# A change to a kernel

A Trainium2 kernel in Tile. Each change is traced through the code before it is run; then its result is given, and at the end why.

## The inputs

From the reference program:

~~~python
D_MODEL = 1024
BATCH = 1
SEQ = 256
DEPTH = 2
CTX_LEN = 256
GRID_W = 64
EPS = 1e-6
BR_WIDTH = D_MODEL // 2
N_BRANCH = 3
DA_SUB = 64
DA_VDIM = 2 * DA_SUB
DA_HEADS = BR_WIDTH // DA_VDIM
DA_QK = DA_HEADS * 2 * DA_SUB
BLOCK_Q = 128
ROPE_BASE = 10000.0
ROPE_NF = DA_SUB // 4
HY_WIDTH = BR_WIDTH
HY_SHORT = 3
HY_BANDS = 16
HY_EMB = 1 + 2 * HY_BANDS
HY_HIDDEN = 64
HY_TARGET = 1e-2
HY_FAST_DECAY = 0.3
HY_SLOW_DECAY = 1.5
HY_MIN_DECAY = math.log(HY_TARGET) / HY_SLOW_DECAY
HY_MAX_DECAY = math.log(HY_TARGET) / HY_FAST_DECAY
GM_WIDTH = BR_WIDTH
GM_GROUPS = 8
GM_CHUNK = 128
COL_K = 0
COL_V = COL_K + DA_QK
COL_Q = COL_V + BR_WIDTH
COL_GA = COL_Q + DA_QK
COL_HY = COL_GA + BR_WIDTH
COL_GB = COL_HY + 3 * HY_WIDTH
COL_GM = COL_GB + BR_WIDTH
COL_GC = COL_GM + 2 * GM_WIDTH
COL_MG = COL_GC + BR_WIDTH
COL_END = COL_MG + N_BRANCH * D_MODEL
N_HEADS = 16
HEAD_DIM = 64
ATTN_DIM = N_HEADS * HEAD_DIM
ROT_DIM = HEAD_DIM // 4
ROPE_THETA = 500000.0
D_FF = 2816
def setup_inputs(seed=0):
    out = dict(first_inputs(seed))
    for name, value in second_inputs(seed + 1).items():
        if name != "x":
            out[name + "_2"] = value
    return out
def setup_inputs(seed=0):
    import zlib
    import numpy as np
    out = dict(_drawn_inputs(seed))
    spreads = {}
    factors = {'da_lambda': 5.81,
     'da_subln': 4.72,
     'hy_short_b': 3.471,
     'gm_ln_g': 8.0,
     'gm_ln_b': 8.0,
     'gm_bs': 2.708,
     'ffn1_norm_2': 5.003,
     'mix_norm_2': 7.568,
     'ffn2_norm_2': 5.536,
     'kv_norm_2': 8.0,
     'final_norm_2': 2.722}
    for name, (base, spread) in spreads.items():
        noise = np.random.default_rng([zlib.crc32(name.encode()), seed]).standard_normal(out[name].shape)
        drawn = base * np.exp(spread * noise) if base else spread * noise
        out[name] = __import__('jax').numpy.asarray(drawn.astype(out[name].dtype))
    for name, factor in factors.items():
        out[name] = (out[name] * factor).astype(out[name].dtype)
    return out
~~~

## The kernel

This version passes the check below. Parts that the changes do not touch are left out, as marked.

~~~python
import math
from contextlib import ExitStack, nullcontext
import numpy as np
import concourse.bass as bass
import concourse.tile as tile
from concourse import mybir
from concourse.masks import make_identity
from concourse._compat import with_exitstack
F32 = mybir.dt.float32
F32R = mybir.dt.float32r
AF = mybir.ActivationFunctionType
OP = mybir.AluOpType
AX = mybir.AxisListType
# ... lines 14 to 20 stand in the diff
    return ap.bitcast(F32)
@with_exitstack
def model(ctx: ExitStack, tc: tile.TileContext, I, COL, out, dump=None):
    nc = tc.nc
    PE, ACT, DVE, POOL, SP = nc.tensor, nc.scalar, nc.vector, nc.gpsimd, nc.sync
    dump = dump or (lambda name, ap: None)
    keep = ctx.enter_context(tc.tile_pool(name="keep", bufs=1))
    wp = ctx.enter_context(tc.tile_pool(name="weights", bufs=1))
    psA = ctx.enter_context(tc.tile_pool(name="psA", bufs=4, space=bass.MemoryType.PSUM))
    psB = ctx.enter_context(tc.tile_pool(name="psB", bufs=1, space=bass.MemoryType.PSUM))
    def bank(shape=(128, 512), tag="aux"):
        return psB.tile(list(shape), F32, name=tag, tag=tag, bufs=2 if tag == "aux" else 1)
    def mbank():
        return psA.tile([128, 512], F32, name="mm", tag="mm")
    bg, owed = [], [0.0]
    def step():
        try:
            owed[0] += next(bg[0])
        except StopIteration:
            bg.pop(0)
    def tick(ns):
        owed[0] = max(owed[0] - ns, 0.0) if bg else 0.0
        if bg and owed[0] == 0.0:
            step()
# ... lines 45 to 48 left out
    ident = keep.tile([128, 128], F32, name="ident")
# ... lines 50 to 52 left out
    def col(name, l=None, n=None):
        o, w = COL[name if l is None else f"{name}{l}"]
        return cols[:, o:o + w] if n is None else cols[:, o + n:o + n + 1]
    mhalf = keep.tile([128, 8], F32, name="mhalf")
# ... lines 57 to 60 left out
    def w2(shape=(128, 512)):
        return pool.tile(list(shape), F32, name="w2", tag="w2", bufs=4)
    def pm(shape=(128, 512)):
        return pool.tile(list(shape), F32, name="pm", tag="pm", bufs=3)
    def sqd(shape=(128, 256)):
        return pool.tile(list(shape), F32, name="sqd", tag="sqd", bufs=2)
    def small(w=1, tag="small"):
        return pool.tile([128, w], F32, name=tag, tag=tag, bufs=8)
    def slot(tag, shape, dt=F32):
# ... lines 70 to 82 stand in the diff
        return raw
    def wload(W, k0, kbn, c0, n):
        raw = rawload(W, k0, kbn, c0, n)
        got = []
        for s in range(0, kbn, 2):
            m = min(2, kbn - s)
            if hlalloc:
                hi, lo = hlalloc.pop(0)
            else:
                hi = wp.tile([128, 2, 512], F32R, name="hi", tag="hi", bufs=4)
                lo = wp.tile([128, 2, 512], F32R, name="lo", tag="lo", bufs=4)
            with tc.high_priority():
# ... lines 95 to 104 stand in the diff
        def go(t, half):
            for kb, hi, lo in half:
                xh, xl = xs_[t](kb)
# ... lines 108 to 114 stand in the diff
            if k0 + 4 < KB and (KB - k0 - 4) >= 2 * tmajor:
                for half in halves:
                    for t in range(len(xs_)):
                        go(t, half)
                halves = []
        cut = len(halves) - tmajor
        for half in halves[:cut]:
            for t in range(len(xs_)):
                go(t, half)
        for t in range(len(xs_)):
            for half in halves[cut:]:
                go(t, half)
            with tc.high_priority():
                evac(t, ps[t][:, :n])
    def linT(W, KB, c0, nb, movs, T, evac, mid=None):
# ... lines 130 to 156 stand in the diff
        last_mm[0] = PE.matmul(o, lhsT=wl, rhs=xh, start=False, stop=stop, skip_group_check=skip)
    def transpose4(src, tag="tr"):
        ps = bank(tag=tag)
        for i, s in enumerate(src):
            PE.transpose(ps[:, i * 128:(i + 1) * 128], s, ident)
        return ps[:, :len(src) * 128].rearrange("p (a b) -> p a b", b=128)
# ... lines 163 to 173 left out
    def unit_tok(h, t):
        hi, lo = halves_of(h)
# ... lines 176 to 178 left out
    def unit_dst(h, t, q):
        hi, lo = halves_of(h)
        c = slice(t * 128, (t + 1) * 128)
        return hi[:, 4 * q:4 * q + 4, c], lo[:, 4 * q:4 * q + 4, c]
    def first():
        xin = I["x"][0].rearrange("(j p) d -> p j d", p=128)
        cin = I["ctx"][0].rearrange("(j p) d -> p j d", p=128)
        xs = xtile()
# ... lines 187 to 192 stand in the diff
        POOL.memset(cfull, 0.0)
        cc = col("c")
        th = small(16)
        ACT.activation(th, cc, AF.Tanh, scale=0.5)
        sc_ = small(16)
        DVE.scalar_tensor_tensor(sc_, th, 1.0, cc, op0=OP.add, op1=OP.mult)
# ... lines 199 to 204 stand in the diff
                for k0 in (0, 4):
                    if full is not False:
                        raw = full.pop(0) if isinstance(full, list) else rawload(I["ada_w"][l], k0, 4, j * 512, 512)
                        quad = [(k0 + i, raw[:, i, :]) for i in range(4)]
                    else:
                        quad = []
                        for i, tag in enumerate(("hi", "lo")):
                            raw = wp.tile([128, 2, 512], F32, name=tag, tag=tag, bufs=4)
                            kk = k0 + 2 * i
                            SP.dma_start(raw, I["ada_w"][l][kk * 128:(kk + 2) * 128, j * 512:(j + 1) * 512]
# ... lines 215 to 231 stand in the diff
                        if j >= 2:
                            g = col("norm_pre", l)[:, (j % 2) * 4:(j % 2) * 4 + 4]
                            DVE.scalar_tensor_tensor(d, d, 1.0, g.unsqueeze(2).to_broadcast([128, 4, 2]),
                                                     op0=OP.add, op1=OP.mult)
                else:
                    rows = w2()
                    POOL.memset(rows, 0.0)
                    for u in range(2):
                        SP.dma_start(rows[2 * u:2 * u + 1, :], I["ada_b"][l:l + 1, j * 512:(j + 1) * 512])
# ... lines 241 to 251 stand in the diff
            DVE.tensor_scalar(n, a, 0.15915494309189535, M, op0=OP.mult, op1=OP.add)
            DVE.tensor_scalar(n, n, -M, None, op0=OP.add)
            for c_ in (6.28125, 0.0019350051879882812, 3.019916050561733e-07):
                DVE.scalar_tensor_tensor(a, n, -c_, a, op0=OP.mult, op1=OP.add)
            DVE.tensor_scalar(a, a, 3.1415925, -3.1415925, op0=OP.min, op1=OP.max)
            ACT.activation(a, a, AF.Sin)
        def hyena_filter(l):
            after = nullcontext if l else lambda: tc.issue_after(last_mm[0].ins)
# ... lines 260 to 281 left out
            A = [pool.tile([128, 2, 512], F32R, name=n, tag=n) for n in ("wh", "wl")]
            B = [st([128, 2, 512]), st([128, 2, 512])]
            fs = [wk[:, 2, :], room[:, 0, :]]
            for tb in range(2):
# ... lines 286 to 299 left out
                DVE.tensor_tensor(h[0], h[0], h[1], op=OP.add)
            yield 2 * GAP
            pk = bank((128, 4, 2), "po")
            with after():
                for tb, h2 in enumerate((wk[:, 0, :], room[:, 1, :])):
# ... lines 305 to 315 stand in the diff
                POOL.dma_start(Fh, I["Fh"])
                POOL.dma_start(Fl, I["Fl"])
            yield 2 * GAP
            Ksp = slot(("s2", "s1")[l], [128, 4, 512])
            K256 = pool.tile([128, 512], F32, name="K256", tag="K256")
            for i in range(4):
                D = A if i < 2 else B
# ... lines 323 to 337 left out
            D, G = st([128, 2, 512]), st([128, 2, 4, 128])
# ... lines 339 to 342 left out
        def norm_rstd(src, xn):
            s2 = small(2)
            for q in range(2):
                ACT.activation(xn[q], src[:, q * 512:(q + 1) * 512], AF.Square, scale=1.0 / 32, accum_out=s2[:, q:q + 1])
            return rsqrt(s2[:, 0:1], s2[:, 1:2], EPS, "rstdb")
        def normT(src):
            xn = [pm(), pm()]
            r = norm_rstd(src, xn)
            for q in range(2):
                DVE.tensor_scalar(xn[q], src[:, q * 512:(q + 1) * 512], r, None, op0=OP.mult)
                yield q, transpose4([xn[q][:, i * 128:(i + 1) * 128] for i in range(4)], ("tr", "po")[q])
        def modulate(xh, mod, u, h, k0):
            for k in range(k0, k0 + 4, 2):
                f = w2((128, 2, 256))
                for i in range(2):
                    if i:
                        ACT.activation(f[:, i, :], xh[:, k + i, :], AF.Identity, scale=mod[:, 1, k + i, u:u + 1],
                                       bias=mod[:, 0, k + i, u:u + 1])
                    else:
# ... lines 362 to 379 stand in the diff
                t = t[:, :ps.shape[1] * ps.shape[2]].rearrange("p (b t) -> p b t", t=ps.shape[2])
            ACT.activation(t, ps, AF.Tanh, scale=0.5)
            DVE.scalar_tensor_tensor(t, t, 1.0, ps, op0=OP.add, op1=OP.mult)
            return t
        spec = []
        def layer(l, hs, last, hooks, mid=None):
            W = I["w_in"][l]
            nu = 1 if last else 2
            T = 256 * nu
            movs = [(u * 256, 256, unit_T(h)) for u, h in enumerate(hs[:nu])]
            toks = [unit_tok(h, t) for h in hs[:nu] for t in range(2)]
# ... lines 391 to 419 left out
            def spectra():
# ... lines 421 to 430 left out
                for u, eo in enumerate(eos):
# ... lines 432 to 436 left out
                    Yh = slot("s2", [128, 4, 512], F32R) if last else xtile((128, 4, 512), F32R)
                    Yl = [pool.tile([128, 2, 512], F32R, name=n, tag=n) for n in ("wh", "wl")]
                    for p in range(2):
# ... lines 440 to 448 left out
                        for o, (a, b_, op) in ((p, (kr, ki, OP.subtract)), (2 + p, (ki, kr2, OP.add))):
                            y, z = w2(), w2()
                            DVE.tensor_tensor(y, U[0], a, op=OP.mult)
                            DVE.tensor_tensor(z, U[1], b_, op=OP.mult)
# ... lines 453 to 473 stand in the diff
                SP.dma_start(rope, I["rope"])
            lp = w2((128, 4, 64))
            SP.dma_start(lp, I["da_lambda"][l:l + 1].partition_broadcast(128))
            lpp = lp.rearrange("p (a b) d -> p a b d", b=2)
            lr = w2((128, 2, 64))
# ... lines 479 to 490 left out
            def qk_evac(dst):
                def f(t, ps):
# ... lines 493 to 498 left out
                    y = w2((128, 8, 64))
                    DVE.tensor_tensor(y, p3, sn, op=OP.mult)
                    DVE.tensor_tensor(dst[:, t, :].rearrange("p (h d) -> p h d", d=64), p3, cs, op=OP.mult)
                    d4 = dst[:, t, :].rearrange("p (a h d) -> p a h d", h=2, d=16)
                    y4 = y.rearrange("p x (a h d) -> p (x a) h d", h=2, d=16)
# ... lines 504 to 509 stand in the diff
            on = []
            def heads():
                on.append(slot("s1", [128, 4, T]) if last else xtile((128, 4, T)))
                gap = GAP
                units = [(h, t) for h in range(4) for t in range(2 * nu)]
# ... lines 515 to 549 left out
                def weights(h, t, p_):
                    nkb = p_.shape[1] // 128
                    pw = transpose4([p_[:, i * 128:(i + 1) * 128] for i in range(nkb)])
                    wt = slot(("wh", "wl")[t % 2], [128, 4, 128])[:, :nkb, :]
                    ACT.activation(wt, pw, AF.Copy)
                    return h, t, wt
                def values(h, t, wt):
                    nkb = wt.shape[1]
                    po = bank(tag="po")[:, 0:128]
                    for i in range(nkb):
                        PE.matmul(po, lhsT=wt[:, i, :], rhs=v_[:, i + 4 - nkb, h * 128:(h + 1) * 128],
                                  start=i == 0, stop=i == nkb - 1)
                    o = sqd((128, 128))
                    ms = small()
                    ACT.activation(o, po, AF.Square, accum_out=ms)
                    DVE.tensor_scalar(ms, ms, 1.0 / 128, EPS, op0=OP.mult, op1=OP.add)
                    POOL.tensor_tensor(ms, ms, mhalf[:, 0:1], op=OP.pow)
                    DVE.tensor_scalar(o, po, ms, None, op0=OP.mult)
                    return h, t, o
                def out(h, t, o):
                    ACT.activation(on[0][:, h, t * 128:(t + 1) * 128], transpose4([o])[:, 0, :], AF.Copy, scale=sub)
# ... lines 571 to 585 stand in the diff
                        yield gap
                    if n + 1 < len(units) and units[n + 1][0] != units[n][0]:
                        yield from stack(units[n + 1][0])
            bg.append(heads())
            if not last:
# ... lines 591 to 702 left out
        def tail(l, hm, gt, res, done):
# ... lines 704 to 707 left out
            def ev(n):
                def f(t, ps):
                    u, j = divmod(t, 2)
                    c = slice(n * 512, (n + 1) * 512)
                    ACT.activation(y[:, t, c], ps, AF.Square, scale=1.0 / 32, accum_out=ssq[t][:, n:n + 1])
                    DVE.tensor_tensor(y[:, t, c], ps, gt[:, u, c], op=OP.mult)
                    if n == 1:
                        r = rsqrt(ssq[t][:, 0:1], ssq[t][:, 1:2], 16 * EPS)
                        for c in (slice(0, 512), slice(512, 1024)):
# ... lines 717 to 724 stand in the diff
        def newmod():
            return pool.tile([128, 2, 8, 2], F32, name="mod", tag="mod", bufs=2)
        cs = slot("s45", [128, 2, 1024])
        xh = [slot("s7", [128, 8, 256]), slot("s8", [128, 8, 256])]
        mod0, mod1 = newmod(), newmod()
# ... lines 730 to 734 left out
        hs = [newh(0), None]
        def norm0(u, s):
            for j in range(2):
                for q, ps in normT(s[:, j, :]):
                    ACT.activation(xh[u][:, 4 * q:4 * q + 4, j * 128:(j + 1) * 128], ps, AF.Copy)
# ... lines 740 to 760 stand in the diff
            if j == 4:
                list(hyena_filter(1))
                gt.append(slot("s2", [128, 2, 1024]))
            ada(0, (j,), None, gt[0])
# ... lines 765 to 768 left out
        res = [xs, slot("s7", [128, 2, 1024])]
        SP.dma_start(res[1], cin)
        hs1 = [None, None]
        def done0(u, j):
            if j == 0:
# ... lines 774 to 779 stand in the diff
            if j == 4:
                gt.append(slot("s2", [128, 1, 1024]))
            ada(1, (j,), None, gt[0])
        hooks = [lambda: None] * 4 + [lambda j=j: gt1(j) for j in (4, 5)]
# ... lines 784 to 789 left out
    def second(xs, g1):
# ... lines 791 to 825 left out
        def ffn(row, Wg, Wu, Wd, g, beside):
# ... lines 827 to 842 left out
            for n0 in range(512, DFF, 512):
                nb = min(4, (DFF - n0) // 128)
# ... lines 845 to 848 left out
                def u_evac(b0, m, ps):
                    DVE.tensor_tensor(sg[b0], sg[b0], ps, op=OP.mult)
                    k = n0 // 128 + b0
                    d = hid[k // 8]
                    split(d[:, 0, k % 8:k % 8 + m, :], d[:, 1, k % 8:k % 8 + m, :], sg[b0])
# ... lines 854 to 859 stand in the diff
                    DVE.scalar_tensor_tensor(x, ps, 0.5, x, op0=OP.mult, op1=OP.add)
                if c:
                    more = [st([128, 2, 512]) for _ in range(4)] + [slot(n, [128, 2, 512], F32R) for n in ("wh", "wl")]
                    tailw = [(more[i], more[i + 1]) for i in (0, 2, 4)]
                lin(Wd, 22, c * 512, 512, ht, d_evac, tmajor=6 * c, last=tailw if c else None)
# ... lines 865 to 874 left out
        def attention(hkv, hq, Wk, ck, Wv, cv, Wq, cq, mask, Wo):
# ... lines 876 to 895 left out
            def kstacks(hf):
                for g in range(2):
                    room = slot(("s45", "h1")[g], [128, 12, 256], F32R)
                    stacks[hf, g] = [room[:, 4 * i:4 * i + 4, :].rearrange("p (i m) t -> p i m t", m=2) for i in range(3)]
                    stack(k[hf], stacks[hf, g][0], g)
                    yield GAP2
            def heads(hf):
                for g in range(2):
                    _, qa, qb = stacks[hf, g]
                    stack(q[hf], qa, g)
# ... lines 906 to 912 stand in the diff
                    qs = slice(t * 128, (t + 1) * 128)
                    ps = bank((128, 2, 256))
                    for m in range(2):
                        PE.matmul(ps[:, m, :], lhsT=qa[:, i, m, qs], rhs=kst[:, i, m, :], start=True, stop=False)
                        PE.matmul(ps[:, m, :], lhsT=qb[:, i, m, qs], rhs=kst[:, i, m, :], start=False, stop=True)
                    s = pm((128, 2, 256))[:, :, :nk]
                    DVE.tensor_tensor(s, ps[:, :, :nk], mk[:, t, None, :nk].to_broadcast([128, 2, nk]), op=OP.add)
                    nm = small(2)
                    DVE.tensor_reduce(nm, s, axis=AX.X, op=OP.max, negate=True)
                    l = small(2)
                    for m in range(2):
                        ACT.activation(s[:, m, :], s[:, m, :], AF.Exp, bias=nm[:, m:m + 1], accum_out=l[:, m:m + 1])
                    DVE.reciprocal(l, l)
                    for m in range(2):
                        DVE.tensor_scalar(s[:, m, :], s[:, m, :], l[:, m:m + 1], None, op0=OP.mult)
                    return s
                def weights(t, g, i, s):
                    pt = transpose4([s[:, m, b * 128:(b + 1) * 128] for m in range(2) for b in range(t + 1)])
                    ACT.activation(pT[t][:, 2 * g + i, :2 * (t + 1), :], pt, AF.Copy)
                begun = []
                for u in [(t, g, i) for t in range(2) for g in range(2) for i in range(2)] + [None] * 2:
                    if len(begun) == 2 or not u:
                        weights(*begun.pop(0))
# ... lines 936 to 943 stand in the diff
                        for b in range(t + 1):
                            for m in range(2):
                                PE.matmul(po[64 * m:64 * m + 64, i, :], lhsT=v[hf][:, b, (2 * i + m) * 64:(2 * i + m + 1) * 64],
# ... lines 947 to 958 stand in the diff
                for half in parts[c]:
                    for kb, hi, lo in half:
                        xh, xl = toks[t](kb)
                        mm3(po[2 * t + c], xh, xl, hi, lo, kb == 0, kb == 7)
                    tick(1300)
            def add(t):
                with tc.high_priority():
                    for c in range(2):
                        x = xs[:, t, c * 512:(c + 1) * 512]
                        DVE.tensor_tensor(x, x, po[2 * t + c], op=OP.add)
            first = [wload(Wo, 0, 4, c * 512, 512) for c in range(2)]
# ... lines 970 to 977 stand in the diff
            add(0)
            out(1, 1, first)
            out(1, 0, rest)
            out(1, 1, rest)
# ... lines 982 to 987 left out
        W = I["a_w_qkv_2"][0]
# ... lines 989 to 1000 left out
        W = I["kv_w_2"]
# ... lines 1002 to 1016 left out
    hi = _round12(x)
    return hi, (x - hi).astype(np.float32)
def _consts():
# ... lines 1020 to 1037 left out
    D = np.concatenate([C[:, 0::2], C[:, 1::2], S[:, 0::2], S[:, 1::2]], 1)
# ... lines 1039 to 1066 left out
    parts, at, n = [], {}, 0
# ... lines 1068 to 1100 left out
def kernel(**inputs):
# ... lines 1102 to 1105 left out
    I = {n: nc.dram_tensor(f"in_{n}", a.shape, F32, kind="ExternalInput").ap() for n, a in arrays.items()}
# ... lines 1107 to 1111 left out
~~~

## The check

Each version is built for the chip and then run in the instruction-level simulator with its race detector on. The run must end, and the outputs must be finite and agree with the reference within bounds. A version can fail by a data race, a semaphore race, a deadlock, NaN or inf, wrong values, a read of memory that it has not written, or a refusal by the build. The simulator fills memory that was never written with NaN and refuses most reads of bytes that still belong to an earlier tile. Tile gives a tile its slot at its first write; tiles of one tag take their slots in the order in which the code first writes them, while other ready work may be reordered; a deadlock over slots is found when the kernel is built. The race detector takes semaphore waits and drains, with what follows from them, as order. Queue order serves between TensorE's matmuls and transposes, except in the row-tile case below; on another engine it does not order a compute instruction's write after an earlier compute instruction's read, whatever the distance. It also counts as data races, when nothing orders them, two engines on one PSUM bank and 32-partition quadrant, reads included; two matmuls from different row tiles of one tiling mode into one bank and quadrant; and two Pool instructions in which different Q7 cores both read or both write the same 16 partitions, the cores being counted from each operand's start partition. A wait on an engine's compute instruction covers its earlier compute instructions. Most reads of SBUF or PSUM bytes last written under another tensor's name are refused, padding included.

## Change 1, to the kernel above

~~~diff
--- before.py
+++ after.py
@@ -14,7 +14,7 @@
 EPS = 1e-6
 CK, CV, CQ, CGA, CHY, CGB, CGM, CGC, CMG = 0, 512, 1024, 1536, 2048, 3584, 4096, 5120, 5632
 DFF = 2816
-GAP = 2000.0
+GAP = 2600.0
 GAP2 = 1000.0
 LAM_INIT = [0.8 - 0.6 * math.exp(-0.3 * l) for l in range(2)]
 def r32(ap):
@@ -70,13 +70,11 @@
         return pool.tile(shape, dt, name=tag, tag=tag, bufs=1)
     def st(shape, dt=F32R):
         return pool.tile(shape, dt, name="st", tag="st", bufs=4)
+    last_split = [None, None]
     def split(hi, lo, src):
-        ACT.activation(hi, src, AF.Copy)
-        DVE.tensor_tensor(lo, src, r32(hi), op=OP.subtract)
-    rawalloc, hlalloc, preloaded = [], [], []
+        last_split[:] = ACT.activation(hi, src, AF.Copy), DVE.tensor_tensor(lo, src, r32(hi), op=OP.subtract)
+    rawalloc, hlalloc, early = [], [], []
     def rawload(W, k0, kbn, c0, n):
-        if preloaded:
-            return preloaded.pop(0)
         raw = rawalloc.pop(0) if rawalloc else wp.tile([128, 4, 512], F32, name="raw", tag="raw", bufs=2)
         SP.dma_start(raw[:, :kbn, :n],
                      W[k0 * 128:(k0 + kbn) * 128, c0:c0 + n].rearrange("(k p) n -> p k n", p=128))
@@ -95,10 +93,11 @@
                 split(hi[:, :m, :n], lo[:, :m, :n], raw[:, s:s + m, :n])
             got.append([(k0 + s + i, hi[:, i, :n], lo[:, i, :n]) for i in range(m)])
         return got
+    last_mm = [None]
     def mm3(o, xh, xl, hi, lo, start, stop):
         PE.matmul(o, lhsT=xh, rhs=hi, start=start, stop=False)
         PE.matmul(o, lhsT=xh, rhs=lo, start=False, stop=False)
-        PE.matmul(o, lhsT=xl, rhs=hi, start=False, stop=stop)
+        last_mm[0] = PE.matmul(o, lhsT=xl, rhs=hi, start=False, stop=stop)
     def lin(W, KB, c0, n, xs_, evac, tmajor=0, last=None):
         ps = [mbank() for _ in xs_]
         halves = []
@@ -108,7 +107,7 @@
                 mm3(ps[t][:, :n], xh, xl, hi, lo, kb == 0, kb == KB - 1)
             tick(len(half) * n * 1.27)
         for k0 in range(0, KB, 4):
-            if last and KB - k0 <= 6:
+            if last and KB - k0 <= 2 * len(last):
                 hlalloc.extend(last)
                 last = None
             halves += wload(W, k0, min(4, KB - k0), c0, n)
@@ -130,27 +129,30 @@
         per = 512 // T
         ps = [mbank() for _ in range((nb + per - 1) // per)]
         for k0 in range(0, KB, 4):
+            halves = early.pop(0) if early else wload(W, k0, 4, c0, nb * 128)
             if k0 == 4 and mid:
-                mid()
-            halves = wload(W, k0, 4, c0, nb * 128)
+                mid[1]()
+            after = nullcontext()
             for which in [[i] for i in range(len(movs))] if k0 == 0 and mid else [range(len(movs))]:
+                if k0 == 0 and mid and which == [1]:
+                    after = mid[0]()
                 for half in halves:
                     for b in range(nb):
                         o = (b % per) * T
                         for kb, hi, lo in half:
                             wh, wl = hi[:, b * 128:(b + 1) * 128], lo[:, b * 128:(b + 1) * 128]
-                            for i in which:
-                                m, w, x = movs[i]
-                                xh, xl = x(kb)
-                                mm3_T(ps[b // per][:, o + m:o + m + w], wh, wl, xh, xl,
-                                      kb == 0 and i == 0 and b % per == 0,
-                                      kb == KB - 1 and i == len(movs) - 1 and (b % per == per - 1 or b == nb - 1), True)
+                            with after() if callable(after) else nullcontext():
+                                for i in which:
+                                    m, w, x = movs[i]
+                                    xh, xl = x(kb)
+                                    mm3_T(ps[b // per][:, o + m:o + m + w], wh, wl, xh, xl,
+                                          kb == 0 and i == 0 and b % per == 0,
+                                          kb == KB - 1 and i == len(movs) - 1 and (b % per == per - 1 or b == nb - 1), True)
                         tick(len(half) * T * 1.27 * len(which) / len(movs))
         for i, p in enumerate(ps):
             m = min(per, nb - i * per)
             with tc.high_priority():
                 evac(i * per, m, p[:, :m * T].rearrange("p (b t) -> p b t", t=T))
-    last_mm = [None]
     def mm3_T(o, wh, wl, xh, xl, start, stop, skip=False):
         PE.matmul(o, lhsT=wh, rhs=xh, start=start, stop=False, skip_group_check=skip)
         PE.matmul(o, lhsT=wh, rhs=xl, start=False, stop=False, skip_group_check=skip)
@@ -187,6 +189,8 @@
         SP.dma_start(xs, xin)
         sel = pool.tile([128, 2], F32, name="sel")
         SP.dma_start(sel, I["sel"])
+        selr = pool.tile([128, 2], F32R, name="selr")
+        DVE.tensor_copy(selr, sel)
         ones = pool.tile([128, 128], F32, name="ones")
         POOL.memset(ones, 1.0)
         cfull = pool.tile([128, 8, 32], F32, name="cfull")
@@ -199,6 +203,7 @@
         DVE.tensor_scalar(sc_, sc_, 0.5, None, op0=OP.mult)
         for u in range(2):
             DVE.tensor_copy(cfull[:, :, 2 * u:2 * u + 1], sc_[:, u * 8:(u + 1) * 8].unsqueeze(2))
+        last_ada = [None]
         def ada(l, js, mod, gt, full=False):
             for j in js:
                 ps = mbank() if full is False else bank()
@@ -215,17 +220,19 @@
                                          .rearrange("(k p) n -> p k n", p=128))
                             quad += [(kk, raw[:, 0, :]), (kk + 1, raw[:, 1, :])]
                     for i, (kb, w) in enumerate(quad):
-                        PE.matmul(ps[32 * i:32 * i + 32, :], lhsT=cfull[:, kb, :], rhs=w,
+                        last_ada[0] = PE.matmul(ps[32 * i:32 * i + 32, :], lhsT=cfull[:, kb, :], rhs=w,
                                             start=k0 == 0, stop=k0 == 4)
                 if j < 4:
                     with tc.high_priority():
-                        pc = ps[:, 0:8].rearrange("p (b c) -> p b c", c=2)
                         half = [sqd(), sqd()]
                         for i, r in enumerate(half):
                             (ACT.copy if i else DVE.tensor_copy)(r, ps[:, i * 256:(i + 1) * 256])
                         for b in range(4):
-                            PE.matmul(pc[:, b, :], lhsT=half[b // 2][:, (b % 2) * 128:(b % 2 + 1) * 128], rhs=sel,
-                                      start=True, stop=True)
+                            c = slice(b * 128, (b + 1) * 128)
+                            PE.transpose(ps[:, c], half[b // 2][:, (b % 2) * 128:(b % 2 + 1) * 128], ident)
+                        pc = small(8, "sum").rearrange("p (b u) -> p b u", u=2)
+                        DVE.tensor_reduce(pc, ps.rearrange("p (b g r) -> p b r g", g=4, r=32)[:, :, 0:3:2, :],
+                                          axis=AX.X, op=OP.add)
                         d = mod[:, j // 2, (j % 2) * 4:(j % 2) * 4 + 4, :]
                         bias = col("ada_b", l)[:, j * 4:j * 4 + 4].unsqueeze(2).to_broadcast([128, 4, 2])
                         DVE.tensor_tensor(d, pc, bias, op=OP.add)
@@ -241,11 +248,13 @@
                     DVE.tensor_tensor(rows, ps, rows, op=OP.add)
                     npb = w2()
                     SP.dma_start(npb, I["norm_post"][l:l + 1, (j - 4) * 512:(j - 3) * 512].partition_broadcast(128))
+                    parts = [pool.tile([128, 512], F32R, name="w2", tag="w2", bufs=4) for _ in range(2)]
+                    split(*parts, rows)
                     for u in range(gt.shape[1]):
-                        g = gt[:, u, :]
                         pg = ps
-                        PE.matmul(pg, lhsT=sel[:, u:u + 1].to_broadcast([128, 128]), rhs=rows, start=True, stop=True)
-                        DVE.tensor_tensor(g[:, (j - 4) * 512:(j - 3) * 512], pg, npb, op=OP.mult)
+                        for i, r in enumerate(parts):
+                            PE.matmul(pg, lhsT=selr[:, u:u + 1].to_broadcast([128, 128]), rhs=r, start=i == 0, stop=i == 1)
+                        DVE.tensor_tensor(gt[:, u, (j - 4) * 512:(j - 3) * 512], pg, npb, op=OP.mult)
         def reduced_sin(a, n, ps, b, f):
             DVE.tensor_scalar(a, ps, b, f, op0=OP.add, op1=OP.mult)
             M = 12582912.0
@@ -305,11 +314,10 @@
                     for b in range(4):
                         PE.matmul(pk[:, b, :], lhsT=h2[:, b * 128:(b + 1) * 128], rhs=ones[:, 0:2],
                                   start=tb == 0 and b == 0, stop=tb == 1 and b == 3, skip_group_check=True)
-            rk = pool.tile([128, 2, 4], F32, name="rk", tag="rk")
+            rk = pool.tile([128, 4], F32, name="rk", tag="rk")
             kk = small(4)
             DVE.tensor_copy(kk.unsqueeze(2), pk[:, :, 0:1])
-            POOL.tensor_tensor(rk[:, 0, :], kk, mhalf[:, :4], op=OP.pow)
-            POOL.tensor_scalar(rk[:, 1, :], rk[:, 0, :], -1.0, None, op0=OP.mult)
+            POOL.tensor_tensor(rk, kk, mhalf[:, :4], op=OP.pow)
             yield 2 * GAP
             Fh, Fl = st([128, 2, 512]), st([128, 2, 512])
             with after():
@@ -362,18 +370,34 @@
                         DVE.tensor_scalar(f[:, i, :], xh[:, k + i, :], mod[:, 1, k + i, u:u + 1],
                                           mod[:, 0, k + i, u:u + 1], op0=OP.mult, op1=OP.add)
                 split(h[:, 0, k:k + 2, :], h[:, 1, k:k + 2, :], f)
+        rests = []
         def make_h(src, j, mod, u, h):
-            for q, ps in normT(src):
-                f = w2((128, 4, 128))
-                for i in range(4):
-                    kb = 4 * q + i
-                    if i % 2:
-                        ACT.activation(f[:, i, :], ps[:, i, :], AF.Identity, scale=mod[:, 1, kb, u:u + 1],
-                                       bias=mod[:, 0, kb, u:u + 1])
-                    else:
-                        DVE.tensor_scalar(f[:, i, :], ps[:, i, :], mod[:, 1, kb, u:u + 1],
-                                          mod[:, 0, kb, u:u + 1], op0=OP.mult, op1=OP.add)
-                split(*unit_dst(h, j, q), f)
+            xn = [pm(), pm()]
+            r = norm_rstd(src, xn)
+            for q in range(2):
+                DVE.tensor_scalar(xn[q], src[:, q * 512:(q + 1) * 512], r, None, op0=OP.mult)
+            def rest():
+                yield (5000, 1000, 6000, 4000)[2 * u + j]
+                for q in range(2):
+                    with tc.high_priority():
+                        with tc.issue_after(last_mm[0].ins):
+                            ps = transpose4([xn[q][:, i * 128:(i + 1) * 128] for i in range(4)], ("tr", "po")[q])
+                        f = w2((128, 4, 128))
+                        for i in range(4):
+                            kb = 4 * q + i
+                            if i % 2:
+                                ACT.activation(f[:, i, :], ps[:, i, :], AF.Identity, scale=mod[:, 1, kb, u:u + 1],
+                                               bias=mod[:, 0, kb, u:u + 1])
+                            else:
+                                DVE.tensor_scalar(f[:, i, :], ps[:, i, :], mod[:, 1, kb, u:u + 1],
+                                                  mod[:, 0, kb, u:u + 1], op0=OP.mult, op1=OP.add)
+                        split(*unit_dst(h, j, q), f)
+                    if q: yield 0
+            rests.append(rest())
+            bg.append(rests[-1])
+        def made(n):
+            while any(r in bg for r in rests[:n]):
+                step()
         def silu2(ps):
             t = w2()
             if len(ps.shape) == 3:
@@ -453,21 +477,27 @@
                             DVE.tensor_tensor(y, y, z, op=op)
                             split(Yh[:, o, :], Yl[o // 2][:, o % 2, :], y)
                         yield (3, 5)[p] * GAP
-                    for b in range(4):
-                        ps = bank(tag="po")[:, 0:256].rearrange("p (a t) -> p a t", a=2)
-                        c = slice(b * 128, (b + 1) * 128)
-                        for n, f in enumerate((0, 3, 1, 2)):
-                            o = ps[:, n // 2, :]
-                            yh, yl = Yh[:, f, c], Yl[f // 2][:, f % 2, c]
-                            for m, (y, g) in enumerate(((yh, 0), (yh, 1), (yl, 0))):
-                                PE.matmul(o, lhsT=y, rhs=G[:, g, f, :], start=n == 0 and m == 0, stop=n == 3 and m == 2,
-                                          skip_group_check=True)
-                        us_ = u_[:, b, u * 256:(u + 1) * 256]
-                        DVE.tensor_scalar(us_, us_, col("hy_bias", l, b), None, op0=OP.mult)
-                        for i, d in enumerate((us_[:, 0:128], us_[:, 128:256][:, ::-1])):
-                            DVE.scalar_tensor_tensor(d, ps[:, 0, :], rk[:, 0, b:b + 1], d, op0=OP.mult, op1=OP.add)
-                            DVE.scalar_tensor_tensor(d, ps[:, 1, :], rk[:, i, b:b + 1], d, op0=OP.mult, op1=OP.add)
-                        yield GAP
+                    ends = []
+                    for fs in ((0, 3), (1, 2)):
+                        ps = bank()
+                        for n, f in enumerate(fs):
+                            mm3(ps, G[:, 0, f, :], G[:, 1, f, :], Yh[:, f, :], Yl[f // 2][:, f % 2, :], n == 0, n == 1)
+                        ends.append(ps)
+                    y, front, back = w2(), w2(), w2()
+                    ACT.activation(y, ends[0], AF.Copy)
+                    DVE.tensor_tensor(front, y, ends[1], op=OP.add)
+                    DVE.tensor_tensor(back, y, ends[1], op=OP.subtract)
+                    yield 3 * GAP
+                    for b0 in (0, 2):
+                        ps = transpose4([e[:, b * 128:(b + 1) * 128] for b in (b0, b0 + 1) for e in (front, back)],
+                                        ("tr", "po")[b0 // 2])
+                        for b in (b0, b0 + 1):
+                            us_ = u_[:, b, u * 256:(u + 1) * 256]
+                            DVE.tensor_scalar(us_, us_, col("hy_bias", l, b), None, op0=OP.mult)
+                            for i, d in enumerate((us_[:, 0:128], us_[:, 128:256][:, ::-1])):
+                                DVE.scalar_tensor_tensor(d, ps[:, 2 * (b - b0) + i, :], rk[:, b:b + 1], d,
+                                                         op0=OP.mult, op1=OP.add)
+                        yield 2 * GAP
             conv_ = spectra()
             bg.append(conv_)
             if l == 0:
@@ -504,6 +534,7 @@
                     for i in range(2):
                         DVE.tensor_tensor(d4[:, :, i, :], d4[:, :, i, :], y4[:, :, 1 - i, :], op=OP.add)
                 return f
+            made(4)
             lin(W, 8, CK, 512, alltoks, qk_evac(k_))
             lin(W, 8, CQ, 512, toks, qk_evac(q_))
             lin(W, 8, CV, 512, alltoks, lambda t, ps: ACT.activation(v_[:, t, :], ps, AF.Copy))
@@ -571,15 +602,17 @@
                 yield from stack(0)
                 s = w = o = None
                 for n in range(len(units) + 2):
-                    if s:
-                        w = weights(*s)
+                    s2 = s
+                    s = None
+                    if n < len(units):
+                        s = scores(*units[n])
+                        yield gap
+                    if s2:
+                        w = weights(*s2)
                         yield gap
                     if o:
                         out(*o)
-                    s = o = None
-                    if n < len(units):
-                        s = scores(*units[n])
-                        yield gap
+                        o = None
                     if w:
                         o = values(*w)
                         w = None
@@ -717,8 +750,29 @@
                             DVE.scalar_tensor_tensor(res[u][:, j, c], y[:, t, c], r, res[u][:, j, c], op0=OP.mult, op1=OP.add)
                         done(u, j)
                 return f
-            for n in range(2):
-                lin(I["w_out"][l], 8, n * 512, 512, toks, ev(n), tmajor=4 * n)
+            room, room2 = slot("mg", [128, 4, 2, 512], F32R), slot("s0", [128, 2, 2, 512], F32R)
+            more = [(room[:, 0], room[:, 1]), (room[:, 2], room[:, 3]), (room2[:, 0], room2[:, 1]),
+                    tuple(slot(t, [128, 2, 512], F32R) for t in ("wh", "wl"))]
+            W = I["w_out"][l]
+            if nu == 2:
+                for n in range(2):
+                    lin(W, 8, n * 512, 512, toks, ev(n), tmajor=4 * n, last=more if n else None)
+                return
+            ps = [[mbank() for _ in toks] for _ in range(2)]
+            def go(t, n, halves):
+                for half in halves:
+                    for kb, hi, lo in half:
+                        mm3(ps[n][t], *toks[t](kb), hi, lo, kb == 0, kb == 7)
+                    tick(1300)
+            parts = [(n, wload(W, k0, 4, n * 512, 512)) for k0, n in ((0, 0), (0, 1))]
+            hlalloc.extend(more)
+            parts += [(n, wload(W, k0, 4, n * 512, 512)) for k0, n in ((4, 0), (4, 1))]
+            for t in range(2):
+                for i, (n, halves) in enumerate(parts):
+                    go(t, n, halves)
+                    if i > 1:
+                        with tc.high_priority():
+                            ev(n)(t, ps[n][t])
         def newh(u):
             p_ = keep if u == 0 else pool
             return p_.tile([128, 2, 8, 256], F32R, name=f"h{u}", tag=f"h{u}", bufs=1)
@@ -740,21 +794,24 @@
         ada(0, (0,), mod0, None)
         norm0(0, xs)
         ada(0, (2,), mod0, None, True)
-        preloaded.append(rawload(I["w_in"][0], 0, 4, CHY + 512, 512))
+        early.append(wload(I["w_in"][0], 0, 4, CHY + 512, 512))
         SP.dma_start(cs, cin)
-        modulate(xh[0], mod0, 0, hs[0], 0)
+        with tc.issue_after(last_split[0].ins):
+            modulate(xh[0], mod0, 0, hs[0], 0)
         norm0(1, cs)
         hs[1] = newh(1)
         modulate(xh[1], mod0, 1, hs[1], 0)
         bg.append(hyena_filter(0))
-        def mid():
+        def mid0():
             rawalloc.extend(held)
             raws = [rawload(I["ada_w"][0], k0, 4, j * 512, 512) for j in (1, 3) for k0 in (0, 4)]
             with tc.high_priority():
                 ada(0, (1, 3), mod0, None, raws)
-            with nullcontext():
-                for u in range(2):
-                    modulate(xh[u], mod0, u, hs[u], 4)
+            return lambda: tc.issue_after(last_ada[0].ins)
+        def mid1():
+            for u in range(2):
+                modulate(xh[u], mod0, u, hs[u], 4)
+        mid = mid0, mid1
         rope = pool.tile([128, 2, 2, 64], F32, name="rope", tag="rope")
         gt = []
         def gt0(j):
@@ -774,6 +831,7 @@
                 hs1[u] = newh(u)
             make_h(res[u][:, j, :], j, mod1, u, hs1[u])
         tail(0, hm, gt[0], res, done0)
+        made(2)
         dump("xs0", xs)
         gt.clear()
         def gt1(j):
@@ -854,6 +912,7 @@
                 linT(Wu, 8, n0, nb, mov, 256, u_evac)
             drain()
             ht = [lambda kb, t=t: unit_tok(hid[kb // 8], t)(kb % 8) for t in range(2)]
+            rawalloc.append(slot("s0", [128, 4, 512]))
             for c in range(2):
                 def d_evac(t, ps):
                     x = xs[:, t, c * 512:(c + 1) * 512]
@@ -906,7 +965,7 @@
                     ACT.activation(qb[0:64], r32(qa[64:128]), AF.Copy)
                     DVE.tensor_copy(qb[64:128], r32(qa[0:64]))
                     yield GAP2
-                pT = [slot(n, [128, 4, 4, 128]) for n in ("s1", "s2")]
+                pT = pTs[hf] = [short[:, hf], slot(("s1", "s0")[hf], [128, 4, 4, 128])]
                 def scores(t, g, i):
                     nk = 128 * (t + 1)
                     kst, qa, qb = stacks[hf, g]
@@ -936,8 +995,8 @@
                     if u:
                         begun.append((*u, scores(*u)))
                     yield GAP2
-                while hf not in v:
-                    yield GAP2
+            def values(hf):
+                pT = pTs[hf]
                 for t in range(2):
                     po = bank((128, 4, 128), "po")
                     for i in range(4):
@@ -947,12 +1006,16 @@
                                           rhs=pT[t][:, i, m * (t + 1) + b, :], start=b == 0, stop=b == t)
                     split(*unit_dst(ho, t, hf), po)
                     yield GAP2
+            pTs = {}
+            short = slot("s2", [128, 2, 4, 2, 128])
             for hf in range(2):
                 k[hf] = proj(Wk, ck + hf * 512, tkv, st([128, 2, 512], F32), 1.0, True, 0 if hf else 4)
                 bg.append(kstacks(hf))
                 q[hf] = proj(Wq, cq + hf * 512, tq, st([128, 2, 512], F32), 0.125, True, 0)
                 bg.append(heads(hf))
+            for hf in range(2):
                 v[hf] = proj(Wv, cv + hf * 512, tkv, slot(("wh", "wl")[hf], [128, 2, 512]), 1.0, False, 0)
+                bg.append(values(hf))
             po = [mbank() for _ in range(4)]
             toks = [unit_tok(ho, t) for t in range(2)]
             def out(t, c, parts):
@@ -970,8 +1033,9 @@
             for t, c in ((0, 0), (0, 1), (1, 0)):
                 out(t, c, first)
             drain()
-            room = [slot(n, [128, 4, 2, 512], F32R) for n in ("s45", "h1")]
-            hlalloc.extend((room[i // 2][:, 2 * (i % 2)], room[i // 2][:, 2 * (i % 2) + 1]) for i in range(4))
+            for n in ('s45', 'h1', 's7', 's8'):
+                room = slot(n, [128, 2, 2, 512], F32R)
+                hlalloc.append((room[:, 0], room[:, 1]))
             rest = [wload(Wo, 4, 4, c * 512, 512) for c in range(2)]
             out(0, 0, rest)
             out(0, 1, rest)
~~~

### Trace

1. The diff, in order.
- `GAP` rises to 2600.
- `split` records its two instructions in `last_split`; `preloaded` becomes `early`, which holds split halves; `mm3` now sets `last_mm`.
- `lin` takes its `last` pairs when `KB - k0 <= 2 * len(last)`.
- `linT` takes `early`, and `mid` becomes a pair.
- `selr` is new, F32R [128,2]. `ada` with j<4 uses four transposes and a reduce into tag "sum"; with j>=4 it uses two more "w2" tiles.
- `rk` shrinks to [128,4].
- `make_h` defers its second half as `rest`, on tags "pm", "tr", "po", "w2"; `made` forces it.
- `spectra` uses two "aux" banks, three "w2" tiles and transposes.
- `heads` issues scores before weights.
- `tail` takes slots "mg", "s0", "wh", "wl" for weights.
- `mid0`/`mid1` are new; `ffn` lends "s0" as a raw buffer; `attention` splits off `values` and changes the slots of `pT` and of the late weights.

2. `ada`, j<4. The matmuls put partial sums in rows 32i+r. `cfull` is zero except columns 0 and 2 (`2 * u`). After the transpose, column b*128+32g+r holds row 32g+r of block b. The view `"p (b g r) -> p b r g"` with `0:3:2` keeps r=0,2, shape [128,4,2,4]; X sums g and gives [128,4,2]. That is the old `sel` product. The copies into `half` read the whole bank before the transposes overwrite it, and Tile tracks that order. The reduce has one PSUM input, within the Trainium skill's PSUM page limit. It closes.

3. `ada`, j>=4. `selr` is written by `DVE.tensor_copy(selr, sel)` after the DMA. `rows` is fully memset, then rows 0 and 2 are loaded and the sum is split; hi and lo accumulate with `start=i == 0, stop=i == 1`. `selr` is 0/1, so no rounding arises there. The four live "w2" tiles (`rows`, `npb`, two parts) just fit `bufs=4`.

4. Could `front` and `back` of `spectra`, live across `yield 3 * GAP`, starve those four? If a hook ran then, two slots would be left and the first part would wait for the release of `front`. That release needs only the later transposes, which read `front`, `back`, `ident` and write banks "tr" and "po". None of these waits on the part or on `ada`'s bank, and other ready work may be reordered. No cycle closes; where the hooks run is left out.

5. `spectra` arithmetic. Old bank halves were f=(0,3) and (1,2), with products yh·G0, yh·G1, yl·G0. New `mm3(ps, G0, G1, Yh, Yl)` gives G0·Yh, G0·Yl, G1·Yh: the same three, transposed. Formerly the back half took +ps0 and -ps1 through `rk[:, 1]`; now `back` is the subtraction. The transpose list is (b0,front),(b0,back),(b0+1,front),(b0+1,back), matching index `2 * (b - b0) + i`. Each DVE add has `y` in SBUF and one bank. The two "aux" banks are filled and read within one step. It closes.

6. `linT` with `mid`. For k0=0, `which` is [0], then [1]; at [1] `mid0` runs `ada` for j=1,3 and returns a callable, so the `with after()` orders u=1 matmuls behind `last_ada`. At k0=4 `mid1` writes blocks 4 to 7 of both units before the matmuls that read them. The `early` halves were loaded for `CHY + 512`; that the first `linT` has this column rests on a left-out line. `nullcontext()` is not callable, so the plain case is taken elsewhere.

7. `make_h` in the layer 0 tail. Suspicion: two "pm" tiles per call, `bufs=3`, held until `rest`. With `tmajor=4`, cut=4-4=0, so each t has four ticks of 1300.
- t=0 ends with rest0 queued.
- t=1: tick 1 starts rest0, owed 5000; then 3700, 2400, 1100. Its evac asks for two more tiles: four live.
- t=2: tick 1 runs rest0's transposes, tick 2 pops it, tick 3 starts rest1 (1000), tick 4 runs it.
- t=3: tick 1 pops rest1, tick 2 starts rest2 (6000), leaving 3400; evac(3) makes four live again.

Does the waiting `xn[1]` block its own release? rest0's transposes depend on `xn` of call 0 and on a t=2 matmul; all four mm banks and all weights were requested before the t loop. So they run without call 1. Rest2 is reached after six `linT` ticks of 650 in layer 1, whose operand `h0` is complete by `made(2)`. No cycle appears.

8. Readers of the deferred halves. Layer 1 has nu=1, so the first matmuls read only unit 0; `made(2)` emits both its tokens. Unit 1 is first used by `alltoks` in the K projection, after `made(4)`. `last_mm` is set long before. The high-priority block closes before `yield 0`, so no context leaks.

9. `tail`. For nu=2, `last=more` has 4 pairs: 8 <= 8 at k0=0, so all four halves use them. For nu=1, four banks, then parts (k0 0,n 0),(0,1),(4,0),(4,1); `i > 1` evacuates n only after kb=7. Ordinary hi/lo cover the first four halves, `more` the rest. Whether "mg" or "s0" still holds a tile read in the tail is in left-out lines 704 to 707 and the layer body.

10. `heads` order. At unit n: scores(n), weights(n-1), out of the previous value, values(n-1). At n=len weights and values of the last unit run; at n=len+1 its `out`. `len(units) + 2` still suffices. `stack` for a new head comes after scores of the old one.

11. `attention`: `out(0, 0, first)` reads blocks 0 to 3 of `ho` before `drain()`. These are written by `values(0)`, now queued behind `heads(1)`. Is it emitted in time? The body of `proj` is left out; as a `lin` of two token tiles it has 8 ticks, each one step since 1300 > 1000. `kstacks` costs 3 steps with its stop; `heads` 2+10+1=13; `values` 3.
- q[0]: kstacks(0), done.
- k[1]: 8 of heads(0).
- q[1]: 5 left of heads(0), then 3 of kstacks(1).
- v[0]: 8 of heads(1).
- v[1]: 5 left, then values(0): t=0 at tick 6, t=1 at tick 7, stop at 8.

So both token halves are written before `first` is used. The count fits, with little slack.

12. `pT`. `short[:, hf]` is [128,4,2,128]; t=0 writes `:2` and reads index m, at most 1. t=1 uses a full [4,4,128] slot, "s1" or "s0", so `values(0)` still finds its data after `heads(1)`. `v[0]` and `v[1]` have separate slots. `kstacks(1)` reuses "s45"/"h1" after heads(0) finished. The late weights take "s45", "h1" after `drain()`, plus "s7", "s8"; who holds those two in `second` is left out. Four pairs meet four halves.

13. `ffn`: "s0" is requested after `drain()`, used by the first `rawload` and released by its splits before attention's "s0".

14. Weighing: no printed line yields a fault. The riskiest new access is `out(0, 0, first)` on `ho`, closed by the tick count that puts `bg.append(values(hf))` output at tick 6 of the last projection. Residual risk lies in slots "mg", "s0", "s7", "s8" whose holders are unseen. The forecast is a pass.

Verdict before the run: it passes the check (chance of passing: 77 in 100).

### Result

The version passed the check.

## Why change 1 passed

A near version read memory that it had not written, or went out of bounds:

~~~text
RuntimeError: Attempt to read data for sbuf tensor h0_5905 (id: 605) accessed memory that's potentially conflicting with
  - h0_5354 (line 744, id: 553)
~~~

From that version to this one (the hunks that bear on the fault; 13 others are left out):

~~~diff
--- before.py
+++ after.py
@@ -365,28 +371,32 @@
                                           mod[:, 0, k + i, u:u + 1], op0=OP.mult, op1=OP.add)
                 split(h[:, 0, k:k + 2, :], h[:, 1, k:k + 2, :], f)
+        rests = []
         def make_h(src, j, mod, u, h):
-            xn = pm()
-            r = norm_rstd(src, [xn, xn])
+            xn = [pm(), pm()]
+            r = norm_rstd(src, xn)
+            for q in range(2):
+                DVE.tensor_scalar(xn[q], src[:, q * 512:(q + 1) * 512], r, None, op0=OP.mult)
             def rest():
-                yield 4000
-                xn = [pm(), pm()]
+                yield (5000, 1000, 6000, 4000)[2 * u + j]
                 for q in range(2):
-                    DVE.tensor_scalar(xn[q], src[:, q * 512:(q + 1) * 512], r, None, op0=OP.mult)
-                yield 1500
-                for q in range(2):
-                    with tc.issue_after(last_mm[0].ins):
-                        ps = transpose4([xn[q][:, i * 128:(i + 1) * 128] for i in range(4)], ("tr", "po")[q])
-                    f = w2((128, 4, 128))
-                    for i in range(4):
-                        kb = 4 * q + i
-                        if i % 2:
-                            ACT.activation(f[:, i, :], ps[:, i, :], AF.Identity, scale=mod[:, 1, kb, u:u + 1],
-                                           bias=mod[:, 0, kb, u:u + 1])
-                        else:
-                            DVE.tensor_scalar(f[:, i, :], ps[:, i, :], mod[:, 1, kb, u:u + 1],
-                                              mod[:, 0, kb, u:u + 1], op0=OP.mult, op1=OP.add)
-                    split(*unit_dst(h, j, q), f)
-                    yield 0
-            bg.append(rest())
+                    with tc.high_priority():
+                        with tc.issue_after(last_mm[0].ins):
+                            ps = transpose4([xn[q][:, i * 128:(i + 1) * 128] for i in range(4)], ("tr", "po")[q])
+                        f = w2((128, 4, 128))
+                        for i in range(4):
+                            kb = 4 * q + i
+                            if i % 2:
+                                ACT.activation(f[:, i, :], ps[:, i, :], AF.Identity, scale=mod[:, 1, kb, u:u + 1],
+                                               bias=mod[:, 0, kb, u:u + 1])
+                            else:
+                                DVE.tensor_scalar(f[:, i, :], ps[:, i, :], mod[:, 1, kb, u:u + 1],
+                                                  mod[:, 0, kb, u:u + 1], op0=OP.mult, op1=OP.add)
+                        split(*unit_dst(h, j, q), f)
+                    if q: yield 0
+            rests.append(rest())
+            bg.append(rests[-1])
+        def made(n):
+            while any(r in bg for r in rests[:n]):
+                step()
         def silu2(ps):
             t = w2()
@@ -525,4 +535,5 @@
                         DVE.tensor_tensor(d4[:, :, i, :], d4[:, :, i, :], y4[:, :, 1 - i, :], op=OP.add)
                 return f
+            made(4)
             lin(W, 8, CK, 512, alltoks, qk_evac(k_))
             lin(W, 8, CQ, 512, toks, qk_evac(q_))
@@ -798,4 +832,5 @@
             make_h(res[u][:, j, :], j, mod1, u, hs1[u])
         tail(0, hm, gt[0], res, done0)
+        made(2)
         dump("xs0", xs)
         gt.clear()
~~~

The easiest break was layer 1 reading `h0` before the deferred half of `make_h` had been emitted. `rest()` writes it through `split(*unit_dst(h, j, q), f)` only when `bg` is stepped, and Tile can order a read only after a write already issued.

The near version deferred the same work behind `yield 4000` and `yield 1500`, with no `made`. Assuming `bg` is empty at the first evacuation and ticks are about 1300, its first rest pops at the first tick of t=3. The second starts at the next tick and still owes about 1400 when the tail ends. Token 1 of `h0` would then be unwritten when layer 1's first `linT` reads all 256 columns. That fits the message: `h0_5905` read bytes conflicting with `h0_5354`. The message names no token, so token 1 is likely. The rule is the check's refusal to read bytes of an earlier tile.

Here the delays `(5000, 1000, 6000, 4000)` and the single `if q: yield 0` let both unit 0 rests emit by t=2's last tick. `made(2)` after `tail` guarantees it whatever the count: it steps until `rests[:2]` have left `bg`. `made(4)` does the same for unit 1 before `lin(W, 8, CK, 512, alltoks, ...)`.

On a chip. No chip run of this version is shown, and a pass in the simulator leaves that open.

The trace in hindsight. Steps 7 and 8 decided it, closing the `h0` reads with `made(2)` and unit 1 with `made(4)`. The last step nevertheless ranked `out(0, 0, first)` riskiest, which the near run does not support.

One statement in step 8 is false: "`made(2)` emits both its tokens". By step 7's own count rest1 emits at t=2's tick 4 and pops at t=3's tick 1, so `made(2)` finds neither and is only the guarantee.

Step 11's tick count recounts correctly but rests on `proj`, left out. Steps 9 and 12 left the holders of "mg", "s0", "s7" and "s8" open, and step 6 the first `linT` column; the pass settles these for the simulator, as it does step 4's "w2" and step 7's "pm" slot doubts.

To carry over. When a tile's writes move into a background generator, count the ticks to its first reader and look for a call such as `made(2)` that forces the generator to finish before that reader is issued.
